# A change to a kernel

A Trainium2 kernel in raw Bass. Each change is traced through the code before it is run; then its result is given, and at the end why.

## The inputs

From the reference program:

~~~python
D_MODEL = 1024
BATCH = 1
SEQ = 512
DEPTH = 4
DEC_BATCH = 8
DEC_SEQ = 1
PAST_LEN = 256
PAGE_SIZE = 128
N_MIXERS = 3
POOL_WINDOWS = (2, 4, 8, 16)
N_POOL_GROUPS = len(POOL_WINDOWS)
POOL_GROUP = D_MODEL // N_POOL_GROUPS
POOL_HIST = max(POOL_WINDOWS) - 1
CONV_WIDTH = 31
CONV_HIST = CONV_WIDTH - 1
N_HEADS = 8
HEAD_DIM = D_MODEL // N_HEADS
QK_DIM = HEAD_DIM // 2
D_FF = -(-8 * D_MODEL // (3 * 256)) * 256
QBLOCK = 128
NORM_EPS = 1e-6
MASK_VALUE = -1e30
N_POOL_LAYERS = len(range(0, DEPTH, N_MIXERS))
N_CONV_LAYERS = len(range(1, DEPTH, N_MIXERS))
N_ATTN_LAYERS = len(range(2, DEPTH, N_MIXERS))
kernel_name = "pool_conv_diffattn_hybrid_step"
~~~

The reference program's inputs, by name, type and shape:

~~~text
x_prompt: float32 [1, 512, 1024]
x_sample: float32 [8, 1, 1024]
state_pool: float32 [2, 8, 15, 1024]
state_conv: float32 [1, 8, 30, 1024]
cache_k: float32 [1, 20, 128, 8, 2, 64]
cache_v: float32 [1, 20, 128, 8, 128]
page_table: int32 [8, 2]
norm_mix: float32 [4, 1024]
norm_ffn: float32 [4, 1024]
pool_w: float32 [2, 4, 256, 256]
pool_scale: float32 [2, 1024]
conv_w_in: float32 [1, 1024, 2048]
conv_b_in: float32 [1, 2048]
conv_dw: float32 [1, 31, 1024]
conv_dw_b: float32 [1, 1024]
conv_ln_g: float32 [1, 1024]
conv_ln_b: float32 [1, 1024]
conv_w_out: float32 [1, 1024, 1024]
conv_b_out: float32 [1, 1024]
attn_w_qkv: float32 [1, 1024, 3072]
attn_q_norm: float32 [1, 64]
attn_k_norm: float32 [1, 64]
attn_lq1: float32 [1, 64]
attn_lk1: float32 [1, 64]
attn_lq2: float32 [1, 64]
attn_lk2: float32 [1, 64]
attn_subln: float32 [1, 128]
attn_w_o: float32 [1, 1024, 1024]
ffn_w_gate: float32 [4, 1024, 2816]
ffn_w_up: float32 [4, 1024, 2816]
ffn_w_down: float32 [4, 2816, 1024]
~~~

## The kernel

This version passes the check below. Parts that the changes do not touch are left out, as marked.

~~~python
import math
from contextlib import ExitStack
import numpy as np
import concourse.bass as bass
from concourse import mybir
F32 = mybir.dt.float32
F32R = mybir.dt.float32r
I32 = mybir.dt.int32
ALU = mybir.AluOpType
ACT = mybir.ActivationFunctionType
AX = mybir.AxisListType
P = 128
D = 1024
KT = D // P
SEQ, DEC = 512, 8
T = SEQ + DEC
# ... lines 17 to 22 left out
HIST_P, HIST_C, TAPS = 15, 30, 31
EPS = 1e-6
LAMBDA_INIT = 0.8 - 0.6 * math.exp(-0.3 * 2)
SCALE = QK ** -0.5
# ... lines 27 to 30 left out
         ("ffn2", 2 * FT + 24, 2 * FT + 8), ("pool1", 2, 8), ("ffn3", 2 * FT + 24, 2 * FT + 8)]
UNIT, TILE = {}, {}
_u = _m = 0
for _name, _units, _tiles in ORDER:
    UNIT[_name], TILE[_name] = _u, _m
    _u, _m = _u + _units, _m + _tiles
# ... lines 37 to 44 stand in the diff
SS, ROOT, RSTD = 0, 5, 10
def sample_row(b, h=0):
    return 32 * (b % 4) + HEADS * (b // 4) + h
KEY_BANKS = DEC * HEADS // 2
TURN_BANK = (0, 1, 2, 0, 1, 2, 3, 1)
def key_takes(n):
    return n // 3 + 1 if n % 3 == 2 else 2 * (n // 3) + n % 3 + 1
class At:
    def __init__(self, start, step=0, i=None):
        self.start, self.step, self.i = start, step, i
# ... lines 55 to 59 left out
    def slot(self, depth):
        assert self.step % depth == 0
        return self.start % depth
    def turn(self, depth):
        assert self.step % depth == 0
        return At(self.start // depth, self.step // depth, self.i)
def at(start, step, i):
    return At(start + step * i) if isinstance(i, int) else At(start, step, i)
def tile_of(t, m):
    if m.i is None:
        return t[:, m.start, :]
    return t[:, bass.ds(m.v, 1), :].rearrange("p o c -> p (o c)")
XIN = {1: 0, 2: 1, 3: 2, 4: 3, 5: 4, 7: 5}
# ... lines 73 to 87 stand in the diff
        for h in range(HEADS):
            for half in range(2):
                row = 32 * g + 2 * h + half
                c[row, C_POS:C_POS + PAST] = 2.0 ** -(h + 1.0) * (np.arange(PAST) - PAST) / SCALE
                c[row, C_SEL + HEADS * g + h] = 1.0
                c[row, C_HALF + half] = 1.0
    bands = c[:, N_CONST:]
    for g, win in enumerate(WINDOWS):
        t, p = np.arange(BAND)[None, :], np.arange(P)[:, None]
        seen = (t >= p) & (t < p + win)
        own = (t == p).astype(np.float32)
        bands[:, B_MAIN + BAND * g:B_MAIN + BAND * (g + 1)] = np.where(seen, 1.0 / win, 0.0) - own
        bands[:, B_EDGE + 16 * g:B_EDGE + 16 * g + 16] = (np.where(seen, 1.0 / np.minimum(t + 1, win), 0.0) - own)[:, 0:16]
# ... lines 101 to 105 left out
def trunk_step(nc, x_prompt, x_sample, state_pool, state_conv, cache_k, cache_v, page_table,
# ... lines 107 to 113 left out
    with ctx:
# ... lines 115 to 119 left out
        def overlay(start):
            at = [start]
            def take(name, shape, dt=F32):
                t = nc.alloc_sbuf_tensor_at(name, shape, dt, offset=at[0])
                at[0] += (4 * int(np.prod(shape[1:])) + 31) // 32 * 32
                take.end = at[0]
                return t
            return take
# ... lines 128 to 139 left out
        const = fixed("const", [P, N_CONST])
        vec = fixed("vec", [P, 379])
# ... lines 142 to 151 left out
        temps_at = place[0]
        take = overlay(temps_at)
# ... lines 154 to 157 left out
        arena_at = take.end
        take = overlay(arena_at)
# ... lines 160 to 164 left out
        ident = const[:, C_ID:C_ID + P]
        blk = const[:, C_BLK:C_BLK + P]
        take = overlay(arena_at)
        mix_hi = take("mix_hi", [P, KT, T], F32R)
        mix_lo = take("mix_lo", [P, KT, T], F32R)
        mixer_at = take.end
        take = overlay(mixer_at)
# ... lines 172 to 183 left out
        assert take.end <= arena_end
        ss_junk = nc.alloc_sbuf_tensor_at("ss_junk", [P, 5, D], F32, offset=arena_at)
        low_at = xin_at + KT * T * 4
        x_turned = nc.alloc_sbuf_tensor_at("x_turned", [P, 4, D], F32, offset=stage_at)
        band_l, hist_l, xs_l, rows_l = (
            nc.alloc_sbuf_tensor_at(name, shape, F32, offset=low_at + 2 * i * T * 4)
            for i, (name, shape) in enumerate((("band_l", [P, N_BAND]), ("hist_l", [DEC * HIST_P, D]),
                                               ("xs_l", [DEC, D]), ("rows_l", [P, D]))))
        POOL_IN = ((x_rows, xs_rows, hist_rows, band_c, stage), (x_turned, xs_l, hist_l, band_l, rows_l))
        take = overlay(mixer_at)
        glu = take("glu", [P, KT, HIST_C + T])
        conv = take("conv", [P, KT, T])
        hist_c = take("hist_c", [P, KT, DEC, TAPS])
        chist_rows = take("chist_rows", [4 * HIST_C, 2, D])
        prod_p = take("prod_p", [P, 3, SEQ])
        assert take.end <= arena_end
# ... lines 200 to 206 stand in the diff
        q_raw, k_raw, v_raw, qn, kn, ln_q, ln_k = (
            take(n, [P, T]) for n in ("q_raw", "k_raw", "v_raw", "qn", "kn", "ln_q", "ln_k"))
        assert take.end <= arena_at
        take = overlay(mixer_at)
        o_tok = take("o_tok", [P, 4, HEADS, P])
        v_page = [take(f"v_page{n}", [P, 2, D]) for n in range(2)]
        head_at = take.end
# ... lines 214 to 221 left out
        small_at = take.end
# ... lines 223 to 231 left out
        take = overlay(head_at)
# ... lines 233 to 237 left out
        take = overlay(temps_at)
# ... lines 239 to 244 left out
        take = overlay(xin_at)
# ... lines 246 to 249 left out
        take = overlay(arena_at)
# ... lines 251 to 258 left out
        acc = nc.alloc_psum_tensor("acc", [P, 4, 512], F32)
        pair = nc.alloc_psum_tensor("pair", [P, 2, 512], F32)
        bank6 = nc.alloc_psum_tensor("bank6", [P, 512], F32)
        bank7 = nc.alloc_psum_tensor("bank7", [P, 512], F32)
        bank = [bank6, bank7]
        def sem(name):
            return ctx.enter_context(nc.semaphore(name))
        landed = [sem(f"landed{s}") for s in range(4)]
        split_hi, split_lo = sem("split_hi"), sem("split_lo")
        units_done = sem("units_done")
        tile_done = sem("tile_done")
        evacuated = sem("evacuated")
        sq_ready, sq_added = sem("sq_ready"), sem("sq_added")
        mean_ready, rstd_ready = sem("mean_ready"), sem("rstd_ready")
        xin_hi_ok, xin_lo_ok = sem("xin_hi_ok"), sem("xin_lo_ok")
        tp_full, tp_taken = sem("tp_full"), sem("tp_taken")
        sg_ready, h_ready, h_hi_ok, h_lo_ok = sem("sg_ready"), sem("h_ready"), sem("h_hi_ok"), sem("h_lo_ok")
        vecs_in = [sem(f"vecs_in{t}") for t in range(2)]
        ident_in, lam_in, hist_in = sem("ident_in"), sem("lam_in"), sem("hist_in")
        rows_in = [sem(f"rows_in{s}") for s in range(5)]
        gains_in = [sem(f"gains_in{q}") for q in range(2)]
        consts_in, bands_in, ss_ready, root_ready = sem("consts_in"), sem("bands_in"), sem("ss_ready"), sem("root_ready")
        band_act, band_dve, band_full = sem("band_act"), sem("band_dve"), sem("band_full")
        hist_done = sem("hist_done")
        smp_full, smp_ready, state_ready = sem("smp_full"), sem("smp_ready"), sem("state_ready")
        ready0 = sem("ready0")
        stored, moved, last_stored = sem("stored"), sem("moved"), sem("last_stored")
        act_seq, dve_seq, pool_seq = sem("act_seq"), sem("dve_seq"), sem("pool_seq")
        mix_hi_ok, mix_lo_ok = sem("mix_hi_ok"), sem("mix_lo_ok")
# ... lines 288 to 294 stand in the diff
        qkn_ready, t_ready, t_taken = sem("qkn_ready"), sem("t_ready"), sem("t_taken")
        qk_ready, s_taken, max_ready, exp_done, a_ready, at_ready, at_taken, pv_done = (
            sem(n) for n in ("qk_ready", "s_taken", "max_ready", "exp_done", "a_ready", "at_ready", "at_taken", "pv_done"))
        bias_ready, o_taken, osq_done, oss_done, saved_s = (
            sem(n) for n in ("bias_ready", "o_taken", "osq_done", "oss_done", "saved_s"))
        rows_stored = [sem(f"rows_stored{s}") for s in range(2)]
        kpage_in = [sem(f"kpage_in{s}") for s in range(DEC)]
        vpage_in = [sem(f"vpage_in{s}") for s in range(DEC)]
        keys_turned, keys_act, keys_dve, keys_scored, dec_zeroed, factors_ok, weighted = (
            sem(n) for n in ("keys_turned", "keys_act", "keys_dve", "keys_scored", "dec_zeroed", "factors_ok", "weighted"))
        s_rows_full, dec_max_ok, dec_exp_ok, select_ok, a_dec_full, a_cols_ok = (
            sem(n) for n in ("s_rows_full", "dec_max_ok", "dec_exp_ok", "select_ok", "a_dec_full", "a_cols_ok"))
        rows_s_full, rows_s_taken, os_in_ok, os_sq_ok, os_scaled, os_back = (
            sem(n) for n in ("rows_s_full", "rows_s_taken", "os_in_ok", "os_sq_ok", "os_scaled", "os_back"))
        roots_in, roots_ok, o_scaled, o_back, lam_sums, lam_exps = (
            sem(n) for n in ("roots_in", "roots_ok", "o_scaled", "o_back", "lam_sums", "lam_exps"))
# ... lines 311 to 315 left out
        TP = {"start": 0, "conv": 12, "pool1": 18, "end": 34}
        @block.sync
        def _(sp):
            def load(n, src, cols=1024):
                if n.i is not None or n.start >= 4:
                    sp.wait_ge(split_lo, (n + -3).v)
# ... lines 322 to 328 left out
            def load_ffn(layer):
# ... lines 330 to 337 left out
                with sp.Fori(0, 2) as i:
                    for c in range(4):
                        for j, (k0, k1) in enumerate(((0, 8), (8, 16), (16, FT))):
                            load(At(base + 2 * FT + 3 * c + j, 12, i),
                                 tiles(ffn_w_down[layer], k0, k1, bass.ds(i * (4 * P) + c * P, P)), (k1 - k0) * P)
            sp.dma_start(const[:, 0:P], shape_constants[:, 0:P]).then_inc(ident_in, 16)
            sp.dma_start(xs_rows[:], x_sample[:, 0, :]).then_inc(rows_in[4], 16)
            for b in range(4):
                sp.dma_start(x_rows[:, b, :], x_prompt[0, b * P:(b + 1) * P, :]).then_inc(rows_in[b], 16)
            sp.dma_start(band_c[:], shape_constants[:, N_CONST:N_CONST + N_BAND]).then_inc(bands_in, 16)
            load_pool(0)
            sp.dma_start(hist_rows[:], state_pool[0].rearrange("b j d -> (b j) d")).then_inc(hist_in, 16)
            for rows in (slice(0, DEC), slice(96, P)):
                sp.dma_start(gain_rows[rows, :], norm_mix[0].partition_broadcast(rows.stop - rows.start)).then_inc(gains_in[0], 16)
            sp.dma_start(const[:, P:N_CONST], shape_constants[:, P:N_CONST]).then_inc(consts_in, 16)
            for q in range(2):
# ... lines 354 to 359 stand in the diff
                if i == 0:
# ... lines 361 to 368 stand in the diff
            def page(dst, cache, b, landed_sem):
                for j in range(2):
                    sp.dma_start(dst[:, j, :], cache[0, bass.ds(table[b][j], 1)].rearrange("o p h d -> p (o h d)")).then_inc(landed_sem, 16)
            ck = cache_k.rearrange("l n p h c d -> l n p h (c d)")
            for h in range(HEADS):
                for j in range(3):
                    load(At(UNIT["qkv"] + 3 * h + j), tiles(attn_w_qkv[0], 0, KT, slice(j * D + h * P, j * D + (h + 1) * P)))
                if h == 0:
                    sp.wait_ge(units_done, UNIT["qkv"])
# ... lines 378 to 382 left out
            sp.wait_ge(units_done, UNIT["w_o"])
# ... lines 384 to 386 left out
            sp.wait_ge(split_lo, UNIT["w_o"] + 2)
            page(v_place[4], cache_v, 4, vpage_in[4])
            sp.wait_ge(keys_scored, 1)
            for b in (1, 2):
                page(v_place[b], cache_v, b, vpage_in[b])
            sp.wait_ge(pv_done, 3 * HEADS)
            sp.wait_ge(oss_done, HEADS)
            for s in range(2):
                sp.wait_ge(rows_stored[s], 16 * HEADS)
# ... lines 396 to 398 left out
            sp.wait_ge(weighted, 1)
# ... lines 400 to 402 left out
            sp.wait_ge(units_done, UNIT["ffn2"] + 2 * FT)
            sp.dma_start(band_l[:], shape_constants[:, N_CONST:N_CONST + N_BAND]).then_inc(bands_in, 16)
            sp.dma_start(hist_l[:], state_pool[1].rearrange("b j d -> (b j) d")).then_inc(hist_in, 16)
# ... lines 406 to 408 left out
            sp.wait_ge(tp_taken, tb + 1)
            sp.dma_start(y_prompt[0].rearrange("(b p) c -> p b c", p=P)[:, :, D - P:D],
                         y_sb[:, KT - 1, 0:SEQ].rearrange("p (b c) -> p b c", b=4)).then_inc(last_stored, 16)
            sp.wait_ge(tp_taken, tb + 2)
            sp.dma_start(y_sample[:, 0, D - P:D], y_sb[0:DEC, KT - 1, SEQ:SEQ + P]).then_inc(last_stored, 16)
            sp.wait_ge(last_stored, 32)
            sp.wait_ge(moved, 48)
            sp.wait_ge(stored, 16 * STORED["end"])
        @block.tensor
        def _(pe):
# ... lines 419 to 444 left out
            def first_unit(n, m, r, xi):
                def before(k):
# ... lines 447 to 450 left out
            def batch(b, parts, dst=None):
                if b >= 2:
                    pe.wait_ge(tp_taken, b - 1)
                to = bank[b % 2]
# ... lines 455 to 550 left out
            def start_vecs(n, t, taken):
                pe.wait_ge(vecs_in[t > 0], 16 * VEC_LOADS[t > 0])
                pe.wait_ge(tp_taken, taken)
                rows_n = (P, P, 123)[t]
                pe.transpose(bank[n == 11][:, 0:rows_n], vec_rows[0:rows_n, t, :], ident[0:rows_n, 0:rows_n]).then_inc(tp_full, 1)
            def start_tile(n, k, to, taken):
                if taken:
                    pe.wait_ge(tp_taken, taken)
# ... lines 559 to 562 left out
            def tails(b, src, col, n, part):
                if b >= 2:
                    pe.wait_ge(tp_taken, b - 1)
# ... lines 566 to 568 left out
            def ffn(layer):
# ... lines 570 to 576 left out
                def down(i):
                    for c in range(4):
                        m = at(m0 + 2 * FT + c, 4, i)
                        for j, (k0, k1) in enumerate(((0, 8), (8, 16), (16, FT))):
                            def before(k):
# ... lines 582 to 594 left out
            def turn_tile(layer, m0, m):
                pe.wait_ge(evacuated, m0 + 2 * FT + m + 1)
                src, tb = (x[:, m, :], TP["pool1"] + 2 * m) if layer == 2 else (x_out[:, m % 4, :], TP["end"] + 2 * m)
                pe.wait_ge(tp_taken, tb - 1)
                for b in range(4):
                    last = pe.transpose(bank6[:, b * P:(b + 1) * P], src[:, b * P:(b + 1) * P], ident)
# ... lines 601 to 606 stand in the diff
                    for half in range(2):
                        n = 2 * i + half
                        if n == 0:
                            first_unit(At(u), At(m0), 2, XIN[2])
                        else:
                            unit(At(u + n), At(m0 + n), xin_hi, xin_lo)
                    if i == 1:
                        pe.wait_ge(hist_in, 48)
# ... lines 615 to 636 stand in the diff
                last.then_inc(cmean, 1)
                for k in range(KT):
                    pe.wait_ge(csq, k + 1)
                    for h in range(2):
                        last = pe.matmul(pair[:, h, 0:HALF], avg[:], glu[:, k, h * HALF:(h + 1) * HALF],
                                         start=k == 0, stop=k == KT - 1)
                last.then_inc(cvar, 1)
                u, m0 = UNIT["conv_out"], TILE["conv_out"]
                for i in range(KT):
                    def before(k):
                        pe.wait_ge(mix_lo_ok, MIX["conv"] + k + 1)
                    unit(At(u + i), At(m0 + i), mix_hi, mix_lo, before=before if i == 0 else None)
            def attention():
                u, m0 = UNIT["qkv"], TILE["qkv"]
                pe.wait_ge(consts_in, 16)
# ... lines 652 to 745 left out
                def step_of(h, j, mid, end):
# ... lines 747 to 749 left out
                    elif h < HEADS:
                        def before(k):
# ... lines 752 to 760 left out
                for h in range(HEADS + 2):
# ... lines 762 to 768 left out
                    def end():
# ... lines 770 to 782 left out
                    def end():
# ... lines 784 to 794 left out
                    def end():
# ... lines 796 to 873 left out
        def _(act):
            seq = [0]
            def step(ins):
                seq[0] += 1
                ins.then_inc(act_seq, 1)
                act.wait_ge(act_seq, seq[0])
# ... lines 880 to 901 left out
            def pool(q):
# ... lines 903 to 913 left out
                if q == 0:
# ... lines 915 to 924 left out
                    act.activation(tok[0:DEC, ROOT + 4:ROOT + 5], tok[0:DEC, SS + 4:SS + 5], ACT.Sqrt, bias=eps[0:DEC],
                                   scale=1.0 / D).then_inc(root_ready, 1)
# ... lines 927 to 935 left out
                act.activation(band_s[:, 0, :, 0:16], band[:, B_EDGE:B_EDGE + 64].rearrange("p (g t) -> p g t", g=4), ACT.Copy,
                               scale=tok[:, RSTD:RSTD + 1]).then_inc(band_act, 1)
# ... lines 938 to 975 left out
            def ffn(layer):
# ... lines 977 to 985 left out
                with act.Fori(0, FT // 2) as i:
                    for c in range(2):
# ... lines 988 to 993 left out
                        act.activation(tile_of(h_hi, f), h_buf[:, c, :], ACT.Copy).then_inc(h_hi_ok, 1)
# ... lines 995 to 1019 left out
            def take_turned(layer, m):
# ... lines 1021 to 1025 left out
                else:
                    take_batch(tb, y_sb[:, m, 0:SEQ], bank6[:, :])
                    take_batch(tb + 1, y_sb[0:DEC, m, SEQ:SEQ + P], bank7[0:DEC, 0:P])
            def conv_mixer():
                u, m0 = UNIT["conv_in"], TILE["conv_in"]
                token_scale(2)
                def tap(w, i):
                    return vec[:, V_DW + w * KT + i:V_DW + w * KT + i + 1]
                def products(f0, f1):
                    for f in range(f0, min(f1, TAPS * len(POOL_TILES))):
                        t, w = divmod(f, TAPS)
                        i = POOL_TILES[t]
                        if w == 0:
                            act.wait_ge(glu_ready, i + 1)
                            act.activation(conv[:, i, 0:SEQ], glu[:, i, 0:SEQ], ACT.Identity, scale=tap(0, i),
                                           bias=vec[:, V_DWB + i:V_DWB + i + 1]).then_inc(prod_ready, 1)
                        else:
                            p = (TAPS - 1) * t + w - 1
# ... lines 1044 to 1055 stand in the diff
                    act.activation(gate_s[:, i % 2, :], act_in[:, 1, :], ACT.Sigmoid,
                                   bias=vec[:, V_BIN + KT + i:V_BIN + KT + i + 1]).then_inc(gate_ready, 1)
                    if i == 1:
                        for b in range(4):
                            take_batch(TP["conv"] + b, hist_c[:, 2 * b:2 * b + 2, :, 0:HIST_C],
                                       bank[b % 2][:, 0:480].rearrange("p (k b j) -> p k b j", k=2, b=DEC))
                    products(8 * i, 8 * i + 4)
# ... lines 1063 to 1085 stand in the diff
                act.wait_ge(cvar, 1)
                step(act.activation(halves(lnb[:]), pair[:, :, 0:HALF], ACT.Ln, bias=eps[:]))
                act.activation(sq[:, 0, :], lnb[:], ACT.Exp, scale=-0.5).then_inc(crstd, 1)
                for k in range(KT):
                    act.wait_ge(cnorm, k + 1)
                    act.activation(conv[:, k, :], glu[:, k, 0:T], ACT.Silu, scale=vec[:, V_LNG + k:V_LNG + k + 1],
                                   bias=vec[:, V_LNB + k:V_LNB + k + 1]).then_inc(cact, 1)
                    act.wait_ge(cact, k + 1)
                    act.activation(mix_hi[:, k, :], conv[:, k, :], ACT.Copy).then_inc(mix_hi_ok, 1)
# ... lines 1095 to 1097 left out
            def attention():
                u, m0 = UNIT["qkv"], TILE["qkv"]
                token_scale(4)
                def norm(i, dst):
                    act.wait_ge(nrm_ready, i + 1)
                    act.activation(halves(dst[:]), pair[:, :, 0:HALF], ACT.Ln, bias=eps[:]).then_inc(nrm_ln, 1)
                    act.wait_ge(nrm_ln, i + 1)
                    act.activation(dst[:], dst[:], ACT.Exp, scale=-0.5).then_inc(nrm_exp, 1)
# ... lines 1106 to 1110 left out
                def exps(g, piece):
                    act.wait_ge(max_ready, 3 * g + piece + 1)
                    for off, i in PIECES[piece]:
                        for c in range(2):
                            w, j = (i + 1) * P, i % 2
                            ins = act.activation(s_buf[:, c, off:off + w], s_buf[:, c, off:off + w], ACT.Exp,
                                                 bias=row_max[:, c, j:j + 1], scale=SCALE, accum_out=row_sum[:, c, j:j + 1])
                    ins.then_inc(exp_done, 1)
                def take_weights(g, piece):
# ... lines 1120 to 1123 left out
                    act.activation(aT[:, 0:w], bank6[:, 0:w], ACT.Copy).then_inc(at_taken, 1)
                def take_keys(i):
                    for n in range(3 * i, min(3 * i + 2, KEY_BANKS)):
                        act.wait_ge(keys_turned, n + 1)
                        b, p = divmod(n, 4)
                        act.activation(k_place[b][:, :, 2 * p * P:2 * (p + 1) * P], acc[:, n % 3, :].rearrange("p (j c) -> p j c", j=2),
                                       ACT.Copy).then_inc(keys_act, 1)
# ... lines 1131 to 1195 left out
                for c in range(2):
                    ins = act.activation(s_dec[:, c, :], s_dec[:, c, :], ACT.Exp, bias=m_dec[:, 2 + c:3 + c], scale=SCALE,
# ... lines 1198 to 1219 left out
                act.activation(mix_hi[:, :, SEQ:T].rearrange("p h (u g) -> p h u g", u=2),
                               bank7[:, 0:R].rearrange("p (g u h) -> p h u g", g=4, u=4)[:, :, 0:2, :], ACT.Copy,
                               scale=sub_gain[:]).then_inc(mix_hi_ok, 1)
# ... lines 1223 to 1235 left out
        def _(dve):
            seq = [0]
            def step(ins):
                seq[0] += 1
                ins.then_inc(dve_seq, 1)
                dve.wait_ge(dve_seq, seq[0])
# ... lines 1242 to 1255 left out
            def pool(q):
# ... lines 1257 to 1323 left out
                if q == 0:
                    split(At(1))
                    dve.wait_ge(lam_in, 64)
                    for j in range(2):
                        dve.tensor_tensor_reduce(out=lam_tmp[:, 0:QK], in0=lam_rows[:, 2 * j, :], in1=lam_rows[:, 2 * j + 1, :],
                                                 scale=1.0, scalar=0.0, op0=ALU.mult, op1=ALU.add,
# ... lines 1330 to 1357 left out
            def ffn(layer):
# ... lines 1359 to 1382 left out
                def down(i):
                    for c in range(4):
# ... lines 1385 to 1392 left out
                        if n.i is not None or n.start + 4 < UNITS:
                            if layer == 2 and n.i is None and m.start == KT - 1:
                                dve.wait_ge(sq_ready, 48)
                                dve.wait_ge(sq_added, 47)
                                dve.tensor_tensor(sqacc[:], sqacc[:], sq[:, 1, :], ALU.add).then_inc(sq_added, 1)
# ... lines 1398 to 1402 left out
                        down(i)
                else:
                    for i in range(2):
                        down(i)
            def conv_mixer():
# ... lines 1408 to 1430 stand in the diff
                            ins.then_inc(conv_dve_ready, 1)
                def samples(half):
                    k = slice(4 * half, 4 * half + 4)
                    step(dve.tensor_copy(hist_c[:, k, :, HIST_C], glu[:, k, HIST_C + SEQ:HIST_C + T]))
                    w = vec[:, V_DW:V_DW + TAPS * KT].rearrange("p (w k) -> p k w", k=KT)[:, k].unsqueeze(2)\
                        .to_broadcast([P, KT // 2, DEC, TAPS])
                    step(dve.tensor_tensor(prod_s[:], hist_c[:, k], w, ALU.mult))
                    step(dve.tensor_reduce(conv[:, k, SEQ:T], prod_s[:], AX.X, ALU.add))
                    b = vec[:, V_DWB + 4 * half:V_DWB + 4 * half + 4].unsqueeze(2).to_broadcast([P, KT // 2, DEC])
                    dve.tensor_tensor(conv[:, k, SEQ:T], conv[:, k, SEQ:T], b, ALU.add).then_inc(conv_s_ready, 1)
                for i in range(KT):
                    n = At(u + 2 * i)
                    dve.wait_ge(units_done, (n + 1).v)
                    if i:
                        dve.wait_ge(glu_ready, i)
# ... lines 1446 to 1454 left out
                    dve.scalar_tensor_tensor(glu[:, i, HIST_C:HIST_C + T], act_in[:, 0, :], vec[:, V_BIN + i:V_BIN + i + 1],
                                             gate_s[:, i % 2, :], ALU.add, ALU.mult).then_inc(glu_ready, 1)
                    if i >= 1:
                        if i == 1:
                            dve.wait_ge(glu_ready, i + 1)
                        taps(8 * i - 8, 8 * i - 4)
                    if i == 3:
                        dve.wait_ge(tp_taken, TP["conv"] + 4)
                        dve.wait_ge(glu_ready, 4)
                        samples(0)
                dve.wait_ge(glu_ready, KT)
# ... lines 1466 to 1468 left out
                for k in range(KT):
                    dve.tensor_tensor(halves(conv[:, k, :]), halves(conv[:, k, :]), acc[:, 0:2, 0:HALF], ALU.subtract).then_inc(cent, 1)
                dve.wait_ge(crstd, 1)
                for j in range(KT + 2):
                    if j < KT:
                        dve.tensor_tensor(glu[:, j, 0:T], conv[:, j, :], sq[:, 0, :], ALU.mult).then_inc(cnorm, 1)
                    if j >= 2:
                        k = j - 2
                        dve.wait_ge(mix_hi_ok, MIX["conv"] + k + 1)
                        dve.tensor_tensor(mix_lo[:, k, :], conv[:, k, :], mix_hi[:, k, :].bitcast(F32), ALU.subtract).then_inc(mix_lo_ok, 1)
# ... lines 1479 to 1485 left out
            def attention():
# ... lines 1487 to 1499 left out
                def maxima(g, piece):
# ... lines 1501 to 1504 left out
                    for off, i in PIECES[piece]:
                        for c in range(2):
                            w, j = (i + 1) * P, i % 2
                            last = dve.tensor_tensor_reduce(
                                out=s_buf[:, c, off:off + w], in0=pair[:, c, off:off + w], in1=bias_h[:, g % 2, SEQ - w:SEQ],
                                scale=1.0, scalar=-3e38, op0=ALU.add, op1=ALU.max, accum_out=row_scl[:, c, j:j + 1])
# ... lines 1511 to 1530 left out
                def take_output(g):
                    dve.wait_ge(pv_done, 3 * g + 3)
                    rows = bank7[:, :].rearrange("p (b c) -> p b c", b=4)
# ... lines 1534 to 1623 left out
                for t in range(2):
                    ins = dve.tensor_scalar(select[:, t, :, HEADS * t:HEADS * t + HEADS],
# ... lines 1626 to 1647 left out
                for t in range(2):
                    here = slice(SEQ + 4 * t, SEQ + 4 * t + 4)
                    ins = dve.scalar_tensor_tensor(mix_lo[:, :, here],
# ... lines 1651 to 1668 left out
        def _(pool_e):
            def add_squares(r):
                for m in range(KT - (r == 6)):
# ... lines 1672 to 1676 left out
                    else:
                        pool_e.wait_ge(sq_added, 8 * r + m - 8)
                        pool_e.tensor_tensor(sqacc[:], sqacc[:], sq[:, m % 2, :], ALU.add).then_inc(sq_added, 1)
            seq = [0]
            def step(ins):
                seq[0] += 1
                ins.then_inc(pool_seq, 1)
                pool_e.wait_ge(pool_seq, seq[0])
# ... lines 1685 to 1694 left out
            def store_stage(b, hist, states_p, states_s):
                pool_e.wait_ge(tp_taken, b)
# ... lines 1697 to 1703 left out
            def rows(src):
# ... lines 1705 to 1713 left out
            for src in (norm_mix, norm_ffn, pool_scale, conv_b_in, conv_dw_b, conv_ln_g, conv_ln_b, conv_b_out,
                        conv_dw[0]):
                rows(src.rearrange("l (k p) -> (l k) p", p=P))
            for j, src in enumerate((attn_q_norm, attn_k_norm)):
                for c in range(2):
                    pool_e.dma_start(vec_rows[120 + j:121 + j, 2, c * QK:(c + 1) * QK], src).then_inc(vecs_in[1], 16)
            pool_e.dma_start(vec_rows[122:123, 2, :], attn_subln).then_inc(vecs_in[1], 16)
            for j, src in enumerate((attn_lq1, attn_lk1, attn_lq2, attn_lk2)):
                pool_e.dma_start(lam_rows[:, j, :], src[0].partition_broadcast(P)).then_inc(lam_in, 16)
            for q in range(2):
                state_rows(q)
                add_squares(6 * q + 1)
# ... lines 1726 to 1731 stand in the diff
                        p = (TAPS - 1) * t + w - 1
                        pool_e.wait_ge(prod_ready, TAPS * t + w + 1)
# ... lines 1734 to 1739 stand in the diff
                k_out = k_rows_p[0, 0].rearrange("(b p) h c d -> p b h (c d)", p=P)
                v_out = v_rows_p[0, 0].rearrange("(b p) h d -> p b h d", p=P)
                def save(dst, h, src):
                    to = dst[:].rearrange("p (g u h) -> p h u g", g=4, u=4)
                    pool_e.tensor_copy(to[:, h, 0:2, :], src[:, SEQ:T].rearrange("p (u g) -> p u g", u=2)).then_inc(saved_s, 1)
                pool_e.wait_ge(consts_in, 16)
                pool_e.wait_ge(stored, 16 * STORED["conv"])
                step(pool_e.memset(q_cols[:], 0.0))
                pool_e.wait_ge(units_done, UNIT["qkv"])
                for h in range(HEADS + 1):
                    if h < HEADS:
                        if h >= 2:
                            pool_e.wait_ge(s_taken, 3 * (h - 1))
                        pool_e.tensor_scalar(bias_h[:, h % 2, :], const[:, C_DIST:C_DIST + SEQ], 2.0 ** -(h + 1) / SCALE, 0.0,
                                             ALU.mult, ALU.add).then_inc(bias_ready, 1)
# ... lines 1755 to 1773 left out
                scale = o_tmp[:, 2, :].rearrange("p (b h) -> p b h", b=4)
# ... lines 1775 to 1819 left out
~~~

## The check

Each version is built for the chip and then run in the instruction-level simulator with its race detector on. The run must end, and the outputs must be finite and agree with the reference within bounds. A version can fail by a data race, a semaphore race, a deadlock, NaN or inf, wrong values, a read of memory that it has not written, or a refusal by the build. The simulator fills memory that was never written with NaN and refuses most reads of bytes that still belong to an earlier tile.

## Change 1, to the kernel above

~~~diff
--- before.py
+++ after.py
@@ -37,8 +37,8 @@
 UNITS = _u
 V_MIX, V_FFN, V_PSCALE, V_BIN, V_DWB, V_LNG, V_LNB, V_BOUT, V_DW, V_QN, V_KN, V_SUB = (
     0, 32, 64, 80, 96, 104, 112, 120, 128, 376, 377, 378)
-C_ID, C_BLK, C_DIST, C_POS, C_SEL, C_HALF = 0, 128, 256, 768, 1024, 1056
-N_CONST = C_HALF + 2
+C_ID, C_BLK, C_DIST, C_POS, C_SEL, C_HALF, C_DIAG = 0, 128, 256, 768, 1024, 1056, 1058
+N_CONST = C_DIAG + 32
 BAND = P + max(WINDOWS)
 B_MAIN, B_EDGE, B_HIST, B_SMP, B_OWN = 0, 4 * BAND, 4 * BAND + 64, 4 * BAND + 96, 4 * BAND + 104
 N_BAND = B_OWN + KT
@@ -73,15 +73,17 @@
 PIECES = (((0, 0), (P, 1)), ((0, 2),), ((0, 3),))
 MIX = {"pool0": 0, "conv": 9, "attn": 17, "pool1": 26}
 VEC_LOADS = (8, 7)
-DVE_TILES, POOL_TILES, PE_TILE, SHARED_TAPS = (1, 3, 5, 7), (0, 2, 4), 6, 20
-PE_TAPS = [(DVE_TILES[-1], w, SHARED_TAPS - 1) for w in range(SHARED_TAPS)] + [(PE_TILE, w, TAPS - 1) for w in range(TAPS)]
-TILES_IN_ORDER = (1, 3, 0, 2, 6, 5, 4, 7)
+DVE_TILES, POOL_TILES, PE_TILES = (1, 3), (0, 2), (4, 5, 6, 7)
+SHIFTS, ROUNDS = 4, 8
+ZW = SEQ + SHIFTS * (ROUNDS - 1)
+TILES_IN_ORDER = (1, 3, 0, 2, 4, 5, 6, 7)
 STORED = {"pool0": 2, "conv": 4, "attn": 4 + 2 * HEADS, "pool1": 6 + 2 * HEADS, "end": 4 + 2 * HEADS + 2 * KT}
 def constants():
     c = np.zeros((P, N_CONST + N_BAND), np.float32)
     c[:, C_ID:C_ID + P] = np.eye(P)
     c[0:QK, C_BLK:C_BLK + QK] = 1.0 / QK
     c[QK:P, C_BLK + QK:C_BLK + P] = 1.0 / QK
+    c[:, C_DIAG:C_DIAG + 32] = np.arange(P)[:, None] % 32 == np.arange(32)[None, :]
     dist = np.arange(SEQ)[None, :] - (SEQ - P) - np.arange(P)[:, None]
     c[:, C_DIST:C_DIST + SEQ] = np.where(dist <= 0, dist, -1e33)
     for g in range(4):
@@ -200,7 +202,12 @@
         x_out = nc.alloc_sbuf_tensor_at("x_out", [P, 4, T], F32, offset=temps_at)
         prod_s = nc.alloc_sbuf_tensor_at("prod_s", [P, KT // 2, DEC, TAPS], F32, offset=temps_at + 5 * 4 * T)
         assert KT // 2 * DEC * TAPS <= 2 * T
-        diag = nc.alloc_sbuf_tensor_at("diag", [P, 4, P], F32, offset=temps_at + 4 * 4 * T)
+        taps_t = nc.alloc_sbuf_tensor_at("taps_t", [P, SHIFTS, ROUNDS, KT // 2], F32, offset=temps_at + 4 * 4 * T)
+        taps_z = nc.alloc_sbuf_tensor_at("taps_z", [P, 4, ROUNDS, KT // 2], F32, offset=temps_at + 4 * 4 * T + 512)
+        take = overlay(arena_at)
+        glu_z = [take(f"glu_z{n}", [P, 4, ZW]) for n in range(2)]
+        diag_z = [take(f"diag_z{n}", [P, ROUNDS, 4, 32]) for n in range(3)]
+        assert take.end <= mixer_at
         act_in = g_buf
         gate_s = sg_buf
         take = overlay(temps_at)
@@ -288,7 +295,8 @@
         glu_ready, gate_ready = sem("glu_ready"), sem("gate_ready")
         conv_dve_ready, conv_pe_ready, conv_s_ready = sem("conv_dve_ready"), sem("conv_pe_ready"), sem("conv_s_ready")
         prod_ready, prod_added = sem("prod_ready"), sem("prod_added")
-        diag_ready, diag_used = sem("diag_ready"), sem("diag_used")
+        taps_ready, taps_in, glu_in = sem("taps_ready"), sem("taps_in"), [sem(f"glu_in{n}") for n in range(2)]
+        diag_ready, tile_stacked = sem("diag_ready"), sem("tile_stacked")
         cmean, cent, csq, cvar, crstd, cnorm, cact = (
             sem(n) for n in ("cmean", "cent", "csq", "cvar", "crstd", "cnorm", "cact"))
         nsq_ready, nrm_ready, nrm_ln, nrm_exp = sem("nsq_ready"), sem("nrm_ready"), sem("nrm_ln"), sem("nrm_exp")
@@ -354,6 +362,15 @@
                 sp.dma_start(pool_state_s[q, :, 0:HIST_P - 1, :], state_pool[q, :, 1:HIST_P, :]).then_inc(moved, 16)
             sp.dma_start(conv_state_s[0, :, 0:HIST_C - 1, :], state_conv[0, :, 1:HIST_C, :]).then_inc(moved, 16)
             load_ffn(0)
+            def shifted(j):
+                i = PE_TILES[j]
+                sp.wait_ge(glu_ready, i + 1)
+                if j >= 2:
+                    sp.wait_ge(tile_stacked, j - 1)
+                for s in range(SHIFTS):
+                    n = ZW if s < SHIFTS - 1 else ZW - SHIFTS
+                    for c in range(4):
+                        sp.dma_start(glu_z[j % 2][32 * s:32 * s + 32, c, 0:n], glu[32 * c:32 * c + 32, i, s:s + n]).then_inc(glu_in[j % 2], 16)
             for i in range(KT):
                 for half in range(2):
                     load(At(UNIT["conv_in"] + 2 * i + half), tiles(conv_w_in[0], 0, KT, slice(half * D + i * P, half * D + (i + 1) * P)))
@@ -361,8 +378,15 @@
                     sp.wait_ge(units_done, UNIT["conv_in"])
                     for t in range(2):
                         sp.dma_start(chist_rows[:, t, :], state_conv[0, 4 * t:4 * t + 4].rearrange("b j d -> (b j) d")).then_inc(hist_in, 16)
+                    sp.wait_ge(taps_ready, 1)
+                    for s in range(SHIFTS):
+                        for c in range(4):
+                            sp.dma_start(taps_z[32 * s:32 * s + 32, c], taps_t[32 * c:32 * c + 32, s]).then_inc(taps_in, 16)
+            shifted(0)
             for i in range(KT):
                 load(At(UNIT["conv_out"] + i), tiles(conv_w_out[0], 0, KT, slice(i * P, (i + 1) * P)))
+                if i in (1, 3, 5):
+                    shifted((i + 1) // 2)
             load_ffn(1)
             table = [[sp.value_load(page_table[b:b + 1, j:j + 1], min_val=0, max_val=cache_k.shape[1] - 1) for j in range(2)]
                      for b in range(DEC)]
@@ -601,6 +625,15 @@
                 last.then_inc(tp_full, 1)
                 pe.wait_ge(tp_taken, tb)
                 pe.transpose(bank7[0:DEC, 0:P], src[:, SEQ:T], ident).then_inc(tp_full, 1)
+            def stacked(j, to):
+                pe.wait_ge(diag_ready, j + 1)
+                pe.wait_ge(glu_in[j % 2], 256 * (j // 2 + 1))
+                for r in range(ROUNDS):
+                    rows = P if r < ROUNDS - 1 else 32 * (SHIFTS - 1)
+                    for c in range(4):
+                        last = pe.matmul(to[32 * c:32 * c + 32, :], diag_z[j % 3][0:rows, r, c, :],
+                                         glu_z[j % 2][0:rows, c, SHIFTS * r:SHIFTS * r + SEQ], start=r == 0, stop=r == ROUNDS - 1)
+                last.then_inc(tile_stacked, 1)
             def conv_mixer():
                 u, m0 = UNIT["conv_in"], TILE["conv_in"]
                 for i in range(KT):
@@ -615,22 +648,28 @@
                         for b in range(4):
                             batch(TP["conv"] + b, [(240 * k + 120 * t, chist_rows[:, t, (2 * b + k) * P:(2 * b + k + 1) * P])
                                                    for k in range(2) for t in range(2)])
+                    if i == 5:
+                        pe.wait_ge(tp_taken, TP["conv"] + 4)
+                        stacked(0, bank6)
+                    if i == 6:
+                        stacked(1, bank7)
+                pe.wait_ge(conv_dve_ready, 1)
+                stacked(2, pair[:, 0, :])
                 pe.wait_ge(glu_ready, KT)
+                pe.wait_ge(conv_pe_ready, 2)
                 for b in range(2):
                     tails(TP["conv"] + 4 + b, glu, SEQ, TAIL_C, b)
                 pe.wait_ge(evacuated, m0 + 2 * KT)
-                for f, (i, w, last_tap) in enumerate(PE_TAPS):
-                    pe.wait_ge(diag_ready, f + 1)
-                    pe.matmul(acc[:, 2 + (i == PE_TILE), :], diag[:, f % 4, :], glu[:, i, w:w + SEQ],
-                              start=w == 0, stop=w == last_tap).then_inc(diag_used, 1)
+                stacked(3, acc[:, 2, :])
                 pe.wait_ge(rstd_ready, 3)
                 pe.wait_ge(conv_s_ready, 2)
-                pe.wait_ge(conv_pe_ready, 2)
                 for j, k in enumerate(TILES_IN_ORDER):
                     if k in DVE_TILES:
                         pe.wait_ge(conv_dve_ready, DVE_TILES.index(k) + 1)
                     elif k in POOL_TILES:
                         pe.wait_ge(prod_added, (TAPS - 1) * (POOL_TILES.index(k) + 1))
+                    else:
+                        pe.wait_ge(conv_pe_ready, PE_TILES.index(k) + 1)
                     for h in range(2):
                         last = pe.matmul(acc[:, h, 0:HALF], avg[:], conv[:, k, h * HALF:(h + 1) * HALF],
                                          start=j == 0, stop=j == KT - 1)
@@ -1044,12 +1083,21 @@
                             if p >= 3:
                                 act.wait_ge(prod_added, p - 2)
                             act.activation(prod_p[:, p % 3, :], glu[:, i, w:w + SEQ], ACT.Copy, scale=tap(w, i)).then_inc(prod_ready, 1)
+                def take_sum(j, summed):
+                    k = PE_TILES[j]
+                    act.wait_ge(tile_stacked, j + 1)
+                    act.activation(conv[:, k, 0:SEQ], summed[:], ACT.Identity,
+                                   bias=vec[:, V_DWB + k:V_DWB + k + 1]).then_inc(conv_pe_ready, 1)
                 for i in range(KT):
                     n = At(u + 2 * i)
                     split(n + 2)
                     if i:
                         products(8 * i - 4, 8 * i)
                     split(n + 3)
+                    if i == 6:
+                        take_sum(0, bank6)
+                    if i == 7:
+                        take_sum(1, bank7)
                     act.wait_ge(evacuated, m0 + 2 * i + 2)
                     if i >= 2:
                         act.wait_ge(glu_ready, i - 1)
@@ -1063,23 +1111,9 @@
                 act.wait_ge(stored, 16 * STORED["pool0"])
                 for b in range(2):
                     take_batch(TP["conv"] + 4 + b, stage[0:TAIL_C, 512 * b:512 * b + 512], bank[b % 2][0:TAIL_C, :])
-                def take_sum(k, used):
-                    act.wait_ge(diag_used, used)
-                    act.activation(conv[:, k, 0:SEQ], acc[:, 2 + (k == PE_TILE), :], ACT.Identity,
-                                   bias=vec[:, V_DWB + k:V_DWB + k + 1]).then_inc(conv_pe_ready, 1)
-                done, last = 8 * KT - 4, TAPS * len(POOL_TILES)
-                for f, (i, w, last_tap) in enumerate(PE_TAPS):
-                    if f >= 4:
-                        act.wait_ge(diag_used, f - 3)
-                    act.activation(diag[:, f % 4, :], ident, ACT.Copy, scale=tap(w, i)).then_inc(diag_ready, 1)
-                    if f == SHARED_TAPS + 3:
-                        take_sum(DVE_TILES[-1], SHARED_TAPS)
-                    if f % 3 != 2 and done < last - 2:
-                        products(done, done + 1)
-                        done += 1
-                products(done, last - 2)
-                take_sum(PE_TILE, len(PE_TAPS))
-                products(last - 2, last)
+                products(8 * KT - 4, TAPS * len(POOL_TILES))
+                take_sum(2, pair[:, 0, :])
+                take_sum(3, acc[:, 2, :])
                 for k in range(KT):
                     act.wait_ge(cent, k + 1)
                     act.activation(glu[:, k, 0:T], conv[:, k, :], ACT.Square).then_inc(csq, 1)
@@ -1408,23 +1442,24 @@
                 u, m0 = UNIT["conv_in"], TILE["conv_in"]
                 dve.wait_ge(rstd_ready, 3)
                 step(dve.memset(glu[:, :, 0:HIST_C], 0.0))
+                n = SHIFTS * KT * (ROUNDS - 1)
+                by_shift = taps_t[:].rearrange("p s r i -> p r s i")
+                step(dve.tensor_copy(by_shift[:, 0:ROUNDS - 1], vec[:, V_DW:V_DW + n].rearrange(
+                    "p (r s i) -> p r s i", r=ROUNDS - 1, s=SHIFTS)[:, :, :, PE_TILES[0]:KT]))
+                step(dve.memset(by_shift[:, ROUNDS - 1], 0.0))
+                dve.tensor_copy(by_shift[:, ROUNDS - 1, 0:SHIFTS - 1], vec[:, V_DW + n:V_DW + TAPS * KT].rearrange(
+                    "p (s i) -> p s i", s=SHIFTS - 1)[:, :, PE_TILES[0]:KT]).then_inc(taps_ready, 1)
                 def taps(f0, f1):
                     for f in range(f0, f1):
                         t, w = divmod(f, TAPS)
                         i = DVE_TILES[t]
                         tap = vec[:, V_DW + w * KT + i:V_DW + w * KT + i + 1]
-                        first = SHARED_TAPS if i == DVE_TILES[-1] else 0
-                        if w < first:
-                            continue
-                        if first and w == first:
-                            dve.wait_ge(conv_pe_ready, 1)
                         tap_sum = pair[:, t % 2, :]
                         out = conv[:, i, 0:SEQ] if w == TAPS - 1 else tap_sum
                         if w == 0:
                             ins = dve.tensor_scalar(out, glu[:, i, 0:SEQ], tap, vec[:, V_DWB + i:V_DWB + i + 1], ALU.mult, ALU.add)
                         else:
-                            before = conv[:, i, 0:SEQ] if w == first else tap_sum
-                            ins = dve.scalar_tensor_tensor(out, glu[:, i, w:w + SEQ], tap, before, ALU.mult, ALU.add)
+                            ins = dve.scalar_tensor_tensor(out, glu[:, i, w:w + SEQ], tap, tap_sum, ALU.mult, ALU.add)
                         if w < TAPS - 1:
                             step(ins)
                         else:
@@ -1726,6 +1761,14 @@
                 if q:
                     break
                 add_squares(2)
+                def diagonals(j):
+                    pool_e.tensor_tensor(diag_z[j % 3][:], const[:, C_DIAG:C_DIAG + 32].unsqueeze(1).unsqueeze(1).to_broadcast([P, ROUNDS, 4, 32]),
+                                         taps_z[:, :, :, j].rearrange("p c r -> p r c").unsqueeze(3).to_broadcast([P, ROUNDS, 4, 32]),
+                                         ALU.mult).then_inc(diag_ready, 1)
+                pool_e.wait_ge(consts_in, 16)
+                pool_e.wait_ge(taps_in, 256)
+                for j in range(3):
+                    diagonals(j)
                 for t, i in enumerate(POOL_TILES):
                     out = conv[:, i, 0:SEQ]
                     for w in range(1, TAPS):
@@ -1734,6 +1777,8 @@
                         if w > 1:
                             pool_e.wait_ge(prod_added, p)
                         pool_e.tensor_tensor(out, out, prod_p[:, p % 3, :], ALU.add).then_inc(prod_added, 1)
+                pool_e.wait_ge(tile_stacked, 1)
+                diagonals(3)
                 store_stage(TP["conv"] + 6, HIST_C, conv_state_p[0, 0], conv_state_s[0, :, HIST_C - 1, :])
                 add_squares(3)
                 add_squares(4)
~~~

### Trace

1. Hunks in order.
   - Constants gain `C_DIAG` (32 columns of `const`).
   - Tile lists become DVE (1,3), Pool (0,2), PE (4,5,6,7), with `ZW` = 512+28 = 540.
   - `diag` becomes `taps_t` and `taps_z`. `glu_z` x2 and `diag_z` x3 are overlaid at `arena_at`.
   - Semaphores: `diag_used` goes; `taps_ready`, `taps_in`, `glu_in[2]` and `tile_stacked` arrive.
   - SP gains `shifted` and the tap DMAs.
   - PE gains `stacked` into bank6, bank7, `pair[:,0]` and `acc[:,2]`.
   - ACT gains `take_sum` at i=6, at i=7 and after the loop.
   - DVE builds `taps_t` and loses the shared tile. Pool gains `diagonals`.

2. Space. `glu_z` takes 2 x 4 x 540 x 4 = 17280 bytes and `diag_z` takes 3 x 8 x 4 x 32 x 4 = 12288, together 29568. The `mix_hi`/`mix_lo` span is 2 x 8 x 520 x 4 = 33280, so `assert take.end <= mixer_at` holds. `taps_t` and `taps_z` are 512 bytes each, inside the 2080 bytes before `prod_s` and inside the old 2048-byte `diag`. `const` grows by 128 bytes; the total cannot be formed.

3. Tap arithmetic. n = 4*8*7 = 224, and `"p (r s i)"` gives tap w = 4r+s, tiles 4..7. The remainder, columns 224..247, is s = 0..2 of round 7. The memset of round 7 is stepped before its partial copy, so all 512 bytes are written before the DMA reads them. `taps_z[32s+p, c, r, i]` receives `taps_t[32c+p, s, r, i]`; shapes are [32,8,4] on both sides. 4x4 DMAs x 16 = 256, matching `wait_ge(taps_in, 256)`.

4. Shifted data. `glu_z[32s+p, c, n]` = glu[32c+p, i, s+n]. For s=2 the source ends at 542 = `HIST_C+SEQ`, inside 550 written columns. Is the short row s=3 (536 columns) read past its end? Round 6 reads 24..535. Round 7 reads 28..539 but only 96 rows, so s=3 is skipped. Taps sum to w = 4r+s, 0..30, as needed.

5. Matmul operands. Output [32,512] at partitions 32c is one bank, one column tile; lhsT is [128 or 96, 32], rhs starts at partition 0. Four chains share a bank, each with `start` at r=0. The Trainium skill's PSUM page says clearing acts per bank and 32-partition quadrant, so the chains stay apart. Each chain covers its own 32 partitions in full.

6. Pool operands. `diag_z` [128,8,4,32] has three free dims; `const` broadcasts over r and c, `taps_z[:, :, :, j]` over the last. All lie in SBUF. (p%32 == q) times the tap for channel 32c+p gives the right diagonal. `consts_in` covers `C_DIAG`.

7. Could arena writes hit ffn0 or pool0 data? SP issues the tap DMAs after `wait_ge(units_done, UNIT["conv_in"])`, and Pool's diagonals follow `taps_in`; `shifted` is later still. All ffn0 matmuls are done. The later `mix_hi` writes follow `cact`, crstd, cvar, cmean and `conv_pe_ready` 4, which follow all of `stacked`. Closed.

8. Is `taps_t` written earlier than `diag` was, over something live? DVE writes after `rstd_ready` 3, so ffn0's temporaries are finished. The exact tenants are in left-out lines 154-157. `prod_s` at 5T is written at i=3; the [4T,5T) tenant is not printed.

9. Early deadlock? SP at i=0 has loaded conv_in units 0 and 1, then waits `taps_ready`, which needs `rstd_ready` 3. The conv loop on ACT splits n+2 and n+3, so units 0 and 1 are split already during ffn0, and PE's first unit needs only them. ACT reaches `token_scale(2)` before asking for unit 2. No printed line needs unit 2 first. Pool starts additions late, but ACT's p=3 only waits for `prod_added` 1, which comes once taps land.

10. Middle deadlock? With conv_in unit 0 as base, load of unit n waits for n-3 splits. PE at i=5 finishes units 10, 11 and waits `glu_in[0]` 256. SP must load unit 15: 12 splits, units 0..11, all done before PE ran 11. Then `glu_ready` 5, from DVE's i=4. PE proceeds; ACT's `take_sum(0)` at i=6 is fed.
    `shifted(1)` follows loads 16 and 17: 14 splits, units 12 and 13, made at i=5 after 10 and 11. It needs `glu_ready` 6, DVE i=5, before ACT's i=6. PE then does 12, 13 and `stacked(1)`; ACT's `take_sum(1)` at i=7 follows splits of 16 and 17, which need 14 and 15, run by PE after `stacked(1)`.

11. Late part. `shifted(2)` needs load 19 (16 splits, unit 15 at i=6) and `tile_stacked` 1. `shifted(3)` needs load 21 (18 splits, unit 17 at i=7) and `tile_stacked` 2. `stacked(3)` needs `diag_ready` 4: Pool ends its 60 additions after ACT's `products(60, 62)`, which follows the tail batches; PE issues `tails` before `stacked(3)`. No cycle.

12. Reuse. `glu_in[0]` gets its second 256 only after `tile_stacked` 1, past PE's first wait, so no increment can stand in for another. `glu_z[0]` and `diag_z[0]` are rewritten after `tile_stacked` 1, `glu_z[1]` after 2.

13. PSUM. bank6 and bank7 are free by `tp_taken` conv+4; tails reuse them after `conv_pe_ready` 2. `pair[:,0]` is free by `conv_dve_ready` 1, since DVE's second tile sums in `pair[:,1]`, another bank. `acc[:,2]` follows `evacuated`. Before cmean each PE tile's `conv_pe_ready` is waited; cvar's write of `pair` comes after that.

14. Counts. Products now number 62; the loop covers 0..59 and the last call 60, 61. `conv_dve_ready` reaches 2. DVE's closing taps range is left out. Square's overwrite of `glu` follows cent, hence `glu_in`, so DMA reads are complete.

15. The riskiest access is PE's `stacked(0)` inside the unit pipeline; it closes because SP's load of unit 15 needs only splits made before PE blocks. The remaining doubt is layout in left-out lines. The forecast is a pass.

Verdict before the run: it passes the check (chance of passing: 77 in 100).

### Result

The version passed the check. It also gave the right result on a Trainium2 chip.

## Why change 1 passed

A near version failed with a semaphore race:

~~~text
SemaphoreRace: SP (I-395) increments semaphore 162:glu_in from 256 to 272 and is not ordered after PE (I-3267)'s wait for it >= 256, which can be met by SP (I-374) (incremented it to 16), SP (I-375) (incremented it to 32), SP (I-376) (incremented it to 48), SP (I-377) (incremented it to 64), SP (I-378) (incremented it to 80), SP (I-379) (incremented it to 96), SP (I-380) (incremented it to 112), SP (I-381) (incremented it to 128), SP (I-382) (incremented it to 144), SP (I-383) (incremented it to 160), SP (I-384) (incremented it to 176), SP (I-385) (incremented it to 192), SP (I-386) (incremented it to 208), SP (I-387) (incremented it to 224), SP (I-388) (incremented it to 240), SP (I-389) (i [cut]
~~~

From that version to this one:

~~~diff
--- before.py
+++ after.py
@@ -296,5 +296,5 @@
         conv_dve_ready, conv_pe_ready, conv_s_ready = sem("conv_dve_ready"), sem("conv_pe_ready"), sem("conv_s_ready")
         prod_ready, prod_added = sem("prod_ready"), sem("prod_added")
-        taps_ready, taps_in, glu_in = sem("taps_ready"), sem("taps_in"), sem("glu_in")
+        taps_ready, taps_in, glu_in = sem("taps_ready"), sem("taps_in"), [sem(f"glu_in{n}") for n in range(2)]
         diag_ready, tile_stacked = sem("diag_ready"), sem("tile_stacked")
         cmean, cent, csq, cvar, crstd, cnorm, cact = (
@@ -371,5 +371,5 @@
                     n = ZW if s < SHIFTS - 1 else ZW - SHIFTS
                     for c in range(4):
-                        sp.dma_start(glu_z[j % 2][32 * s:32 * s + 32, c, 0:n], glu[32 * c:32 * c + 32, i, s:s + n]).then_inc(glu_in, 16)
+                        sp.dma_start(glu_z[j % 2][32 * s:32 * s + 32, c, 0:n], glu[32 * c:32 * c + 32, i, s:s + n]).then_inc(glu_in[j % 2], 16)
             for i in range(KT):
                 for half in range(2):
@@ -628,5 +628,5 @@
             def stacked(j, to):
                 pe.wait_ge(diag_ready, j + 1)
-                pe.wait_ge(glu_in, 256 * (j + 1))
+                pe.wait_ge(glu_in[j % 2], 256 * (j // 2 + 1))
                 for r in range(ROUNDS):
                     rows = P if r < ROUNDS - 1 else 32 * (SHIFTS - 1)
~~~

The easiest place to break is the completion count of the shifted copies. `shifted(j)` issues 16 DMAs of 16 each, 256 per tile, and `shifted(1)` waits only for `glu_ready` 6, not for PE's `stacked(0)`. With a single `glu_in`, tile 1's first copy can raise the count while PE still waits for 256. The near run reports exactly that: SP's increment from 256 to 272 is not ordered after PE's wait for >= 256.

The DMA page of the Trainium skill gives the hazard: when DMAs in flight share a semaphore, a later one's increments can fill the count before earlier data has landed. PE could then read `glu_z[0]` incomplete.

Here `.then_inc(glu_in[j % 2], 16)` gives each buffer its own semaphore, and `pe.wait_ge(glu_in[j % 2], 256 * (j // 2 + 1))` asks for 256, then 512. The next user of the same semaphore, j+2, is held by `sp.wait_ge(tile_stacked, j - 1)`: for j=2 that is 1, for j=3 it is 2. `tile_stacked` rises on the last matmul of the tile, after PE passed its wait on that semaphore. So no increment for tile 2 can meet tile 0's wait. The same line protects `glu_z[j % 2]` from being overwritten while PE reads it.

The trace in hindsight. The forecast was right. Step 12 decided it: it named both the semaphore reuse and the buffer reuse and tied them to `tile_stacked`, though it did not say that tiles 0 and 1 need separate semaphores because nothing orders `shifted(1)` after `stacked(0)` or after the landing of tile 0's copies. Step 8 rested on left-out lines for the tenant before `taps_t`, step 2 left the SBUF total unformed, and step 14 did not see the range of the last DVE taps call. The pass settles these for the simulator and the build, and the chip run gave the right result too.

To carry over. When DMAs fill alternating buffers, check that each in-flight buffer has its own completion semaphore, or that no increment for one buffer can meet the wait for another, and that the next fill of that buffer is issued only after an event that follows the consuming engine's last read of it.
